# A change to a kernel

A Trainium2 kernel in raw Bass. Each change is traced through the code before it is run; then its result is given, and at the end why.

## The inputs

From the reference program:

~~~python
D_MODEL = 1024
BATCH = 1
SEQ = 256
DEPTH = 1
SSD_EXPAND = 2
SSD_D_INNER = SSD_EXPAND * D_MODEL
SSD_HEAD_DIM = 64
SSD_HEADS = SSD_D_INNER // SSD_HEAD_DIM
SSD_GROUPS = 4
SSD_HEADS_PER_GROUP = SSD_HEADS // SSD_GROUPS
SSD_STATE = 128
SSD_CONV = 4
SSD_CHUNK = 128
SSD_CONV_CH = SSD_D_INNER + 2 * SSD_GROUPS * SSD_STATE
SSD_DT_MIN = 0.001
SSD_DT_MAX = 0.1
DA_HEAD_DIM = 64
DA_HEADS = D_MODEL // (2 * DA_HEAD_DIM)
DA_V_DIM = 2 * DA_HEAD_DIM
DA_WIDTH = DA_HEADS * 2 * DA_HEAD_DIM
Q_BLOCK = 128
N_BRANCH = 2
D_FF = 2816
EPS = 1e-6
IN_SIZES = [SSD_D_INNER, SSD_CONV_CH, SSD_HEADS, DA_WIDTH, DA_WIDTH, DA_WIDTH, N_BRANCH * D_MODEL]
D_IN_PROJ = sum(IN_SIZES)
IN_SPLITS = np.cumsum(IN_SIZES)[:-1].tolist()
ROPE_THETA = 10000.0
BLOCK = 128
HEAD_DIM = 64
SWA_HEADS = 8
SWA_KV_HEADS = 2
SWA_GROUP = SWA_HEADS // SWA_KV_HEADS
WINDOW = 128
MLA_HEADS = 8
MLA_NOPE_DIM = 64
MLA_ROPE_DIM = 32
MLA_V_DIM = 64
MLA_QK_DIM = MLA_NOPE_DIM + MLA_ROPE_DIM
def setup_inputs(seed=0):
    out = dict(first_inputs(seed))
    for name, value in second_inputs(seed + 1).items():
        if name != "x":
            out[name + "_2"] = value
    return out
def setup_inputs(seed=0):
    import zlib
    import numpy as np
    out = dict(_drawn_inputs(seed))
    spreads = {}
    factors = {'gate_b': 8.0,
     'ssd_conv_b': 3.617,
     'ffn2_post_g': 3.24,
     'mix_norm_g_2': 8.0,
     'swa_sinks_2': 61.656,
     'q_norm_g_2': 8.0,
     'kv_norm_g_2': 8.0,
     'ffn_norm_g_2': 5.275,
     'final_norm_g_2': 8.237}
    for name, (base, spread) in spreads.items():
        noise = np.random.default_rng([zlib.crc32(name.encode()), seed]).standard_normal(out[name].shape)
        drawn = base * np.exp(spread * noise) if base else spread * noise
        out[name] = __import__('jax').numpy.asarray(drawn.astype(out[name].dtype))
    for name, factor in factors.items():
        out[name] = (out[name] * factor).astype(out[name].dtype)
    return out
~~~

## The kernel

This version passes the check below. Parts that the changes do not touch are left out, as marked.

~~~python
import math
from contextlib import ExitStack
import numpy as np
import concourse.bass as bass
from concourse import mybir
ALU = mybir.AluOpType
ACT = mybir.ActivationFunctionType
AX = mybir.AxisListType
F32 = mybir.dt.float32
F32R = mybir.dt.float32r
BF16 = mybir.dt.bfloat16
P = 128
D = 1024
KD = D // P
NT = 2
# ... lines 16 to 19 left out
HIDE = -1e30
SSD_INNER, SSD_GROUPS, SSD_HEADS, SSD_P, SSD_N = 2048, 4, 32, 64, 128
HPG = SSD_HEADS // SSD_GROUPS
# ... lines 23 to 27 left out
SWA_HEADS, SWA_KV, HD = 8, 2, 64
MLA_HEADS, NOPE, ROPE, MLA_V = 8, 64, 32, 64
MLA_QK = NOPE + ROPE
Q_RANK, KV_RANK = 384, 256
# ... lines 32 to 64 left out
C_Q = C_DT + SSD_HEADS
# ... lines 66 to 76 left out
WIDTH = {U_XZ + 2: KD * SSD_HEADS}
# ... lines 78 to 102 left out
GC = {}
# ... lines 104 to 108 left out
ROW = dict(dt_bias=0, a_log=32, skip=64, sinks=96)
N_ROWS = ROW["sinks"] + SWA_HEADS
def tables():
    r, c = np.arange(P)[:, None], np.arange(P)[None, :]
    hide = lambda keep: np.where(keep, 0.0, HIDE)
    causal = hide(r >= c)
    near = np.where(r >= c, r - c, -HIDE)
    cols = dict(
        ident=np.eye(P), upto=r <= c, after=r > c,
# ... lines 118 to 124 stand in the diff
        ang = (np.arange(TOK, dtype=np.float32)[:, None] * inv[None, :].astype(np.float32)).astype(np.float32)
        for f, fn in (("cos", np.cos), ("sin", np.sin)):
            t = fn(ang.astype(np.float64)).astype(np.float32)
            cols[f"{f}_{name}"] = t.reshape(NT, P, dim // 2).transpose(1, 0, 2).reshape(P, -1)
    at, n = {}, 0
    for k, v in cols.items():
        at[k] = (n, n + v.shape[1])
        n += v.shape[1]
    return np.concatenate([np.asarray(v, np.float32) for v in cols.values()], 1), at, n
TABLES, T_AT, N_TABLES = tables()
class Steps:
    def __init__(self, eng, sem):
        self.eng, self.sem, self.n = eng, sem, 0
    def inc(self, ins):
        self.n += 1
        ins.then_inc(self.sem, 1)
        return self.n
    def wait(self):
        self.eng.wait_ge(self.sem, self.n)
    def link(self, ins):
        self.inc(ins)
        self.wait()
def program(nc, w, out):
    with ExitStack() as ctx:
        def sb(name, shape, dt=F32):
            return ctx.enter_context(nc.sbuf_tensor(name, shape, dt))
        def sem(name):
            return ctx.enter_context(nc.semaphore(name))
        WL = sb("WL", [P, RING, UNIT], F32R)
        RAW = nc.alloc_sbuf_tensor_at("RAW", [P, RING, UNIT], F32, offset=nc.sbuf_base - 4 * RING * UNIT)
        WH = sb("WH", [P, RING, UNIT], F32R)
        H = sb("H", [P, NT, D])
        XN = sb("XN", [P, NT, D])
        XTH = sb("XTH", [P, KD, TOK], F32R)
        XTL = sb("XTL", [P, KD, TOK], F32R)
        KTH = sb("KTH", [P, 1024], F32R)
        KTL = sb("KTL", [P, 1024], F32R)
        SCAN = nc.alloc_sbuf_tensor_at("SCAN", [P, 2048], F32, offset=nc.sbuf_base - 2 * 4 * 1024)
        BUF1 = sb("BUF1", [P, NT, 2048])
        BUF2 = sb("BUF2", [P, NT, 2048])
        QK = sb("QK", [P, 8, 2, TOK])
        V = sb("V", [P, NT, D])
        GAIN = sb("GAIN", [P, 2048])
        SCR = sb("SCR", [P, 3072])
# ... lines 169 to 176 stand in the diff
        EX = sb("EX", [P, 2, NT, SSD_HEADS])
        SM = sb("SM", [P, 40])
        ACC = ctx.enter_context(nc.psum_tensor("ACC", [P, 4, 512], F32))
        PS = [ACC[:, i, :] for i in range(4)]
        PS += [ctx.enter_context(nc.psum_tensor(f"PS{i}", [P, 512], F32)) for i in range(4, 8)]
        def tab(name):
            return TAB[:, T_AT[name][0]:T_AT[name][1]]
        SUBLN = COLS[:, GC["subln"]:GC["subln"] + 1]
        IDENT, UPTO, AFTER = tab("ident"), tab("upto"), tab("after")
        BT = XN[:, 0, :].rearrange("p (g t) -> p g t", g=SSD_GROUPS)
# ... lines 187 to 194 stand in the diff
        HS = SCR[:, 512:1024].rearrange("p (t c) -> p t c", t=NT)
        TB = SCR[:, 1024:2048]
        MB = SCR[:, 0:2048].rearrange("p (b c) -> p b c", b=4)
        SMAP = SCR[:, 0:768].rearrange("p (m k) -> p m k", m=2)
        ATT = SCR[:, 768:1152]
        PT = SCR[:, 1152:1536]
        SQJ = SCR[:, 1536:1792]
        PROJ = BUF1[:].rearrange("p t c -> p (t c)")[:, 0:NT * PJ].rearrange("p (t c) -> p t c", t=NT)
        QM = SCR[:, 0:1536].rearrange("p (t h c) -> p t h c", t=NT, h=MLA_HEADS)
        KM = SCR[:, 1536:3072].rearrange("p (t h c) -> p t h c", t=NT, h=MLA_HEADS)
# ... lines 205 to 208 left out
        GPRE = SCR[:, 2048:3072]
# ... lines 210 to 212 left out
        raw = [sem(f"weights_loaded{i}") for i in range(RING)]
        w_hi, w_lo, w_used = sem("weights_hi"), sem("weights_lo"), sem("weights_used")
        x_loaded = [sem(f"x_loaded{t}") for t in range(NT)]
        loaded, tab_loaded, stored = sem("loaded"), sem("tables_loaded"), sem("stored")
        lam_loaded = sem("lam_loaded")
        gain_loaded, gpre_loaded, tile_half = map(sem, ("gain_loaded", "pre_gain_loaded", "first_tile_of_pair"))
        chunk_half = sem("chunk_half")
        act_steps, dve_steps, pool_steps = sem("act_steps"), sem("dve_steps"), sem("pool_steps")
        rstd_ok, xn_ok, xn_turned, xt_hi, xt_lo = map(sem, ("rstd_ok", "xn_ok", "xn_turned", "xt_hi", "xt_lo"))
        ident_loaded = sem("ident_loaded")
        swa_half = sem("swa_branch_half")
        gate0_kept = sem("gate0_kept")
        branch_half = sem("branch_half")
        h_turned = sem("hidden_turned")
        gate_ok, h_ready, hT_hi, hT_lo = map(sem, ("gate_ok", "hidden_ready", "hidden_hi", "hidden_lo"))
        y_sq, y_rs, h_done = map(sem, ("y_squares", "y_rstd", "h_done"))
# ... lines 229 to 239 stand in the diff
        lam_dot, lam_exp, lam_ok = map(sem, ("lam_dot", "lam_exp", "lam_ok"))
        scores, s_ready, p_exp, attn_ok, p_turned, p_kept, pv, o_kept, o_sq, o_rs, o_ok = map(
            sem, ("scores", "scores_masked", "probs", "attn_ok", "probs_turned", "probs_kept", "pv", "o_kept",
                  "o_squares", "o_rstd", "o_ok"))
        g_logit, gates_ok, merged, acc_read = map(sem, ("gate_logits", "gates_ok", "merged", "acc_read"))
        proj_kept, lat_rs, lat_ok, lat_turned, lat_hi, lat_lo, q_kept, kv_kept = map(
            sem, ("proj_kept", "lat_rstd", "lat_ok", "lat_turned", "lat_hi", "lat_lo", "q_kept", "kv_kept"))
        swa_roped, kdup_ok, swa_turned, swa_kept, mla_roped, kcat_ok, g2_kept, mla_turned, mla_kept = map(
            sem, ("swa_roped", "kdup_ok", "swa_turned", "swa_kept", "mla_roped", "kcat_ok", "gate2_kept",
                  "mla_turned", "mla_kept"))
        sc2, s2_ready, p2_exp, p2_turned, p2_kept, pv2, o2_kept, gates2 = map(
            sem, ("scores2", "scores2_masked", "probs2", "probs2_turned", "probs2_kept", "pv2", "o2_kept", "gates2"))
# ... lines 252 to 270 left out
        def _(sp):
            def load(c, src, wide, at=0, total=None):
                s = slot(c)
                rows = src.shape[0] // P
# ... lines 275 to 277 left out
                sp.dma_start(RAW[:, s, 0:rows * total].rearrange("p (k c) -> p k c", c=total)[:, :, at:at + wide],
# ... lines 279 to 287 left out
            def ffn_loads(u0, gate, up, down):
                for n, (kind, j) in enumerate(FF):
                    if kind == "d":
                        load(u0 + n, down[j * 256:(j + 1) * 256, :], D)
                    else:
                        gate_up(u0 + n, "ab".index(kind), j, gate, up)
                    if u0 == U_FFN1 and n == 0:
                        sp.dma_start(H[:, 1, :], x_in[:, 1, :]).then_inc(x_loaded[1], 16)
                    if u0 == U_FFN1 and n == 1:
                        sp.dma_start(TAB[:, P:], w["tables"][:, P:]).then_inc(tab_loaded, 16)
                        sp.dma_start(COLS[:], w["cols"]).then_inc(loaded, 16)
                        sp.dma_start(ROWS[:], w["rows"].partition_broadcast(P)).then_inc(loaded, 16)
# ... lines 300 to 310 left out
            sp.dma_start(IDENT, w["tables"][:, 0:P]).then_inc(ident_loaded, 16)
# ... lines 312 to 342 left out
        def _(act):
            own = Steps(act, act_steps)
            splits = iter(range(U_END))
            def split_hi():
# ... lines 347 to 351 left out
                nc.scalar.activation(WH[:, s, 0:n], RAW[:, s, 0:n], ACT.Copy).then_inc(w_hi, 1)
            def rsqrt(dst, src, n, signal, eps_scale=1.0 / D):
                own.wait()
                own.link(nc.scalar.activation(dst, src, ACT.Ln, scale=eps_scale, bias=EPS))
                nc.scalar.activation(dst, dst, ACT.Exp, scale=-0.5).then_inc(signal, 1)
# ... lines 357 to 359 left out
            def h_rstd(n, t):
# ... lines 361 to 367 left out
                nc.scalar.activation(RS[:, t:t + 1], RS[:, t:t + 1], ACT.Exp, scale=-0.5).then_inc(rstd_ok, 1)
            def xn_hi(n, t):
                for q in range(2):
                    act.wait_ge(xn_turned, 4 * n + 2 * t + q + 1)
                    nc.scalar.activation(XTH[:, 4 * q:4 * q + 4, t * P:(t + 1) * P],
                                         PS[6 + q][:].rearrange("p (k c) -> p k c", k=4), ACT.Copy).then_inc(xt_hi, 1)
            def chunk_tile(a, b, t):
                act.wait_ge(w_used, b + 1) if t else act.wait_ge(chunk_half, CHUNK[a] + 1)
            def ffn(f, u0):
                n0 = FF_STEPS * f
                def hidden_hi(j):
                    act.wait_ge(h_turned, n0 + j + 1)
                    nc.scalar.activation(KTH[:, half_of(j)], PS[6][:], ACT.Copy).then_inc(hT_hi, 1)
# ... lines 381 to 398 left out
            def y_rstd(m, unit, t, half):
# ... lines 400 to 405 left out
                nc.scalar.activation(RS[:, 8 + t:9 + t], RS[:, 8 + t:9 + t], ACT.Exp, scale=-0.5,
                                     bias=math.log(0.5) if half else 0.0).then_inc(y_rs, 1)
# ... lines 408 to 424 left out
            def kt_hi(n, prev_unit, scale=1.0):
                act.wait_ge(k_turned, n + 1)
                act.wait_ge(w_used, prev_unit)
                nc.scalar.activation(KTH[:, half_of(n)], PS[7][:], ACT.Copy, scale=scale).then_inc(k_hi, 1)
            def products(n0, u0, n, scale=1.0, turned=False):
                for j in range(n):
                    if j or not turned:
                        if j == 2:
                            act.wait_ge(tile_half, HALF[u0])
                        kt_hi(n0 + j, u0 + j - 1, scale)
# ... lines 435 to 449 left out
            def z_silu(n, a, b):
                for t in range(NT):
                    chunk_tile(a, b, t)
                    nc.scalar.activation(BUF2[:, t, n * 512:(n + 1) * 512], PS[4 + t][:], ACT.Silu).then_inc(z_kept, 1)
            for m, (kind, n, h) in enumerate(XZ):
                c = U_XZ + m
                if kind == "x":
                    act.wait_ge(w_used, c + 1)
                    if n:
                        act.wait_ge(conv_silu, n)
                    for f in range(2):
                        j = 2 * n + f
                        tap = GC["conv_w"] + 3 * XBC_TILES + j
                        ins = nc.scalar.activation(CONV[:, f * TOK:(f + 1) * TOK],
                                                   PS[n % 2][:, f * TOK:(f + 1) * TOK], ACT.Identity,
                                                   scale=COLS[:, tap:tap + 1],
                                                   bias=COLS[:, GC["conv_b"] + j:GC["conv_b"] + j + 1])
# ... lines 467 to 469 left out
                    if n < 8:
                        if n:
                            act.wait_ge(x_turned, n)
                        nc.scalar.activation(XSIL, CONV, ACT.Silu).then_inc(conv_silu, 1)
                    else:
                        nc.scalar.activation(BC[:, (n - 8) * 512:(n - 7) * 512], CONV, ACT.Silu).then_inc(conv_silu, 1)
                elif kind == "z":
# ... lines 477 to 482 stand in the diff
                    act.wait_ge(dt_abs, 1)
                    own.wait()
                    nc.scalar.activation(DT[:, 1, :], DT[:, 1, :], ACT.Exp).then_inc(dt_exp, 1)
                    act.wait_ge(lam_dot, 1)
                    nc.scalar.activation(SM[:, 36:38], SM[:, 36:38], ACT.Exp).then_inc(lam_exp, 1)
                    nc.scalar.preload_act_table(ACT.Silu)
                    z_silu(0, U_XZ, U_XZ + 1)
            ln_exp()
            act.wait_ge(cums_neg, 1)
            nc.scalar.activation(EX[:].rearrange("p a t h -> p (a t h)"), PS[3][:, 0:128], ACT.Exp).then_inc(cums_exp, 1)
            def qkv(u):
                n = u - U_QKV
                split_hi()
                if n == 13:
                    for t in range(NT):
                        chunk_tile(U_GATE0, U_GATE0 + 1, t)
                        nc.scalar.activation(BUF1[:, t, 0:512], PS[gate_bank(0, t)][:], ACT.Copy).then_inc(gate0_kept, 1)
                elif n == 12:
                    pass
                elif n < 8:
                    act.wait_ge(w_used, u + 1)
                    nc.scalar.activation(QK[:, 2 * (n % 4):2 * (n % 4) + 2, n // 4, :],
                                         PS[5 - n % 2][:].rearrange("p (f t) -> p f t", f=2),
                                         ACT.Copy).then_inc(qkv_kept, 1)
                elif n % 2:
                    for t in range(NT):
                        chunk_tile(u - 1, u, t)
                        nc.scalar.activation(V[:, t, (n - 9) * 256:(n - 7) * 256], PS[v_bank(n // 2 - 4, t)][:],
                                             ACT.Copy).then_inc(qkv_kept, 1)
            qkv(U_QKV)
            u = U_QKV + 1
# ... lines 514 to 526 stand in the diff
                    n = r - 1
                    if n % 2 == 0:
                        act.wait_ge(ssd_st, n + 1)
                        nc.scalar.activation(STATE, PS[6][:], ACT.Copy).then_inc(state_ok, 1)
                    act.wait_ge(y_gated, n + 1)
                    act.wait_ge(ssd_m, min(r + 1, 8)) if r < 8 else None
                    own.inc(nc.scalar.activation(T1, Y, ACT.Square, accum_out=SS[:, 4:5]))
                    rsqrt(RS[:, 4:5], SS[:, 4:5], n + 1, y_rms, 1.0 / GW)
                for _u in range(beside(r)):
                    qkv(u)
                    u += 1
            kt_hi(0, 0)
            for h in range(9):
                if h:
                    act.wait_ge(p_turned, h)
                    nc.scalar.activation(PT, PS[6][:, 0:384], ACT.Copy).then_inc(p_kept, 1)
                if h < 8:
# ... lines 544 to 547 left out
                    for m in range(2):
                        for i, ks in enumerate((slice(0, P), slice(P, 3 * P))):
                            n = 2 * i + m
                            ins = nc.scalar.activation(SMAP[:, m, ks], SMAP[:, m, ks], ACT.Exp, scale=0.125,
                                                       bias=SM[:, 4 + n:5 + n], accum_out=SM[:, 8 + n:9 + n])
                            if i == 0:
                                own.inc(ins)
                        ins.then_inc(p_exp, 1)
                if h:
                    act.wait_ge(o_kept, h)
                    for i in range(NT):
                        own.wait()
                        own.inc(nc.scalar.activation(SQJ[:, i * P:(i + 1) * P], XN[:, i, (h - 1) * P:h * P], ACT.Square,
# ... lines 561 to 579 left out
            for q in range(6):
                split_hi()
                if q % 2:
                    for t in range(NT):
                        chunk_tile(U_IN2 + q - 1, U_IN2 + q, t)
                        nc.scalar.activation(PROJ[:, t, q // 2 * IN2_W:(q // 2 + 1) * IN2_W],
                                             PS[in2_bank(q // 2, t)][:, 0:IN2_W], ACT.Copy).then_inc(proj_kept, 1)
                if q == 3:
                    own.wait()
                    act.wait_ge(proj_kept, 4)
                    for t in range(NT):
                        own.inc(nc.scalar.activation(XN[:, t, 0:Q_RANK], PROJ[:, t, LAT0:LAT0 + Q_RANK], ACT.Square,
                                                     scale=Q_RANK ** -0.5, accum_out=SS[:, t:t + 1]))
                        own.inc(nc.scalar.activation(XN[:, t, Q_RANK:Q_RANK + KV_RANK],
                                                     PROJ[:, t, LAT0 + Q_RANK:KR0], ACT.Square,
                                                     scale=KV_RANK ** -0.5, accum_out=SS[:, 2 + t:3 + t]))
                    rsqrt(RS[:, 0:4], SS[:, 0:4], 1, lat_rs, 1.0)
            def g2(n):
                split_hi()
                if n % 2:
                    for t in range(NT):
                        chunk_tile(g2_unit(n - 1), g2_unit(n), t)
                        nc.scalar.activation(BUF2[:, t, n // 2 * 512:(n // 2 + 1) * 512], PS[t][:],
                                             ACT.Copy).then_inc(g2_kept, 1)
            for j in range(3):
                act.wait_ge(lat_turned, 1 + j // 2)
                ins = nc.scalar.activation(KTH[:, j * TOK:(j + 1) * TOK],
                                           PS[6 + j // 2][:, (j % 2) * TOK:(j % 2 + 1) * TOK], ACT.Copy,
                                           scale=COLS[:, GC["q_lat"] + j:GC["q_lat"] + j + 1])
# ... lines 609 to 611 left out
            def swa_keep(r):
                act.wait_ge(swa_turned, r + 1)
                dst = GAIN[:, r * 512:(r + 1) * 512]
                nc.scalar.activation(dst, PS[(6, 4, 6)[r]][:], ACT.Copy).then_inc(swa_kept, 1)
# ... lines 616 to 623 left out
            for j in range(2):
                ins = nc.scalar.activation(KTH[:, j * TOK:(j + 1) * TOK], PS[7][:, j * TOK:(j + 1) * TOK], ACT.Copy,
                                           scale=COLS[:, GC["kv_lat"] + j:GC["kv_lat"] + j + 1])
# ... lines 627 to 633 left out
            for b in range(4):
                nc.scalar.activation(V[:, b // 2, (b % 2) * 512:(b % 2 + 1) * 512], PS[2 + b][:],
                                     ACT.Copy).then_inc(kv_kept, 1)
            for r in range(9):
                if r == 8:
                    kt_hi(16, U_OSWA - 1)
                if r < 8:
                    act.wait_ge(mla_turned, r + 1)
                    nc.scalar.activation(QK[0:MLA_QK, r, :, :], PS[7][0:MLA_QK, :].rearrange("p (a t) -> p a t", a=2),
                                         ACT.Copy).then_inc(mla_kept, 1)
                if r:
                    for a in range(2):
                        act.wait_ge(p2_turned, 2 * (r - 1) + a + 1)
                        nc.scalar.activation(PT2[a], PS[4 + a][:, 0:384], ACT.Copy).then_inc(p2_kept, 1)
                if r < 6:
                    g2(2 + r)
                if r < 8:
                    for a in range(2):
                        act.wait_ge(s2_ready, 2 * r + a + 1)
                        scale = (HD ** -0.5, MLA_QK ** -0.5)[a]
                        for i in range(NT):
                            p = SC[a][:, i * P:i * P + P * (i + 1)]
                            ins = nc.scalar.activation(p, p, ACT.Exp, scale=scale, bias=SM[:, 2 * a + i:2 * a + i + 1],
                                                       accum_out=SM[:, 4 + 2 * a + i:5 + 2 * a + i])
                            if a == 0 or i == 0:
                                own.inc(ins)
                        if a == 0:
                            ins = nc.scalar.activation(SM[:, 8:10], SM[:, 0:2], ACT.Exp,
                                                       bias=ROWS[:, ROW["sinks"] + r:ROW["sinks"] + r + 1])
# ... lines 663 to 683 left out
        def _(pool):
            def gain(name, n=1):
                pool.dma_start(GAIN[:, 0:n * D], w[name].partition_broadcast(P)).then_inc(gain_loaded, 16)
            def pre_gain(name):
                pool.dma_start(GPRE, w[name].partition_broadcast(P)).then_inc(gpre_loaded, 16)
            pre_gain("ffn1_pre_g")
            gain("ffn1_post_g")
            pool.wait_ge(xn_ok, 4)
            pre_gain("mix_pre_g")
            pool.wait_ge(h_done, NT)
# ... lines 694 to 712 stand in the diff
                nc.gpsimd.tensor_tensor(Y.rearrange("p (h c) -> p h c", h=HPG),
                                        BUF1[:, c, g * GW:(g + 1) * GW].rearrange("p (h c) -> p h c", h=HPG),
                                        skip.unsqueeze(2).to_broadcast([P, HPG, SSD_P]), ALU.mult).then_inc(skip_ok, 1)
            pool.wait_ge(ys_ok, 8)
            gain("gate_b", 2)
            pre_gain("ffn2_pre_g")
            pool.wait_ge(g_logit, 8)
# ... lines 720 to 725 left out
            for t in range(NT):
                ins = nc.gpsimd.tensor_copy(
                    KDUP[:, t], PROJ[:, t, KA0:VA0].rearrange("p (j c) -> p j c", j=SWA_KV).unsqueeze(2)
                    .to_broadcast([P, SWA_KV, 2, HD]))
# ... lines 730 to 735 left out
        def _(dve):
            own = Steps(dve, dve_steps)
            tt, ts, stt = nc.vector.tensor_tensor, nc.vector.tensor_scalar, nc.vector.scalar_tensor_tensor
            splits = iter(range(U_END))
            def split_lo():
# ... lines 741 to 745 left out
                tt(WL[:, s, 0:n], RAW[:, s, 0:n], WH[:, s, 0:n].bitcast(F32), ALU.subtract).then_inc(w_lo, 1)
            def xn(n, t):
                dve.wait_ge(rstd_ok, NT * n + t + 1)
                dve.wait_ge(gpre_loaded, 16 * (n + 1))
                for q in range(2):
                    a = slice(q * 512, (q + 1) * 512)
                    stt(XN[:, t, a], H[:, t, a], RS[:, t:t + 1], GPRE[:, a], ALU.mult, ALU.mult).then_inc(xn_ok, 1)
            def xn_lo(n, t):
                for q in range(2):
                    dve.wait_ge(xt_hi, 4 * n + 2 * t + q + 1)
                    a = (slice(None), slice(4 * q, 4 * q + 4), slice(t * P, (t + 1) * P))
                    tt(XTL[a], PS[6 + q][:].rearrange("p (k c) -> p k c", k=4), XTH[a].bitcast(F32),
                       ALU.subtract).then_inc(xt_lo, 1)
            def ffn(f, u0):
                n0 = FF_STEPS * f
                def hidden_lo(j):
                    dve.wait_ge(hT_hi, n0 + j + 1)
                    tt(KTL[:, half_of(j)], PS[6][:], KTH[:, half_of(j)].bitcast(F32), ALU.subtract).then_inc(hT_lo, 1)
                for j in range(FF_STEPS):
# ... lines 765 to 769 left out
                    for t in range(NT):
                        dve.wait_ge(gate_ok, 2 * (n0 + j) + t + 1)
                        tt(HS[:, t, :], PS[4 + t][:, 256:512], SG[:, t, :], ALU.mult).then_inc(h_ready, 1)
# ... lines 773 to 780 left out
            def y_gain(m, unit, t):
# ... lines 782 to 784 left out
                own.inc(tt(TB,
                           ACC[:, 2 * t:2 * t + 2, :].rearrange("p b c -> p (b c)"), GAIN[:, 0:D], ALU.mult))
            def residual(m, t):
                dve.wait_ge(y_rs, NT * post_no[m] + t + 1)
                own.wait()
                stt(H[:, t, :], TB, RS[:, 8 + t:9 + t], H[:, t, :],
                    ALU.mult, ALU.add).then_inc(h_done, 1)
            def add_h(m, unit, t):
                dve.wait_ge(tile_half, HALF[unit - 1]) if t == 0 else dve.wait_ge(w_used, unit + 1)
                for h in range(2):
                    s = H[:, t, h * 512:(h + 1) * 512]
                    ins = tt(s, PS[2 * t + h][:], s, ALU.add)
                    ins.then_inc(h_done, 1) if h else own.inc(ins)
# ... lines 798 to 818 left out
            def kt_lo(n, scale=None):
                dve.wait_ge(k_hi, n + 1)
                if scale is None:
                    ins = tt(KTL[:, half_of(n)], PS[7][:], KTH[:, half_of(n)].bitcast(F32), ALU.subtract)
                else:
                    ins = stt(KTL[:, half_of(n)], PS[7][:], scale, KTH[:, half_of(n)].bitcast(F32), ALU.mult, ALU.subtract)
# ... lines 825 to 827 left out
            def products(n0, u0, n, scale=None, turned=False):
                for j in range(n):
                    if j or not turned:
                        kt_lo(n0 + j, scale)
# ... lines 832 to 838 left out
            xn(0, 0)
            xn_lo(0, 0)
            split_lo()
            xn(0, 1)
            split_lo()
            xn_lo(0, 1)
            split_lo()
# ... lines 846 to 853 stand in the diff
            def x_keep(m):
                dve.wait_ge(x_turned, m + 1)
                nc.vector.tensor_copy(
                    BUF1[:, :, m * 256:(m + 1) * 256].rearrange("p t (f c) -> p f t c", f=2),
                    PS[6 + m % 2][:].rearrange("p (f t c) -> p f t c", f=2, t=NT)).then_inc(x_kept, 1)
            def step_sizes(c):
                dve.wait_ge(w_used, U_XZ + 3)
                bias = ROWS[:, ROW["dt_bias"]:ROW["dt_bias"] + 32].unsqueeze(1).to_broadcast([P, NT, 32])
                tt(DT[:, 0, :].rearrange("p (t h) -> p t h", t=NT),
                   PS[2][:].rearrange("p (t c) -> p t c", t=NT)[:, :, 0:32], bias, ALU.add).then_inc(dt_raw, 1)
                dve.wait_ge(dt_raw, 1)
                stt(DT[:, 1, :], DT[:, 0, :], -1.0, DT[:, 0, :], ALU.mult, ALU.min).then_inc(dt_abs, 1)
                own.link(ts(DT[:, 0, :], DT[:, 0, :], 0.0, None, ALU.max))
                dve.wait_ge(lam_loaded, 16)
                lam = XDT[:, 0:256].rearrange("p (a b c) -> p a b c", a=2, b=2)
                T1L = T1[:, 0:128].rearrange("p (a c) -> p a c", a=2)
                own.link(tt(T1L, lam[:, :, 0, :], lam[:, :, 1, :], ALU.mult))
                nc.vector.tensor_reduce(SM[:, 36:38], T1L, AX.X, ALU.add).then_inc(lam_dot, 1)
                split_lo()
                dve.wait_ge(dt_exp, 1)
                e, y, z, q = DT[:, 1, :], DT[:, 2, :], DT[:, 3, :], DT[:, 4, :]
                own.link(ts(y, e, 2.0, None, ALU.add))
                own.link(nc.vector.reciprocal(y, y))
                own.link(tt(y, y, e, ALU.mult))
                own.link(tt(z, y, y, ALU.mult))
                own.link(ts(q, z, 1.0 / 15, None, ALU.mult))
                for d in (13, 11, 9, 7, 5, 3):
                    own.link(stt(q, q, 1.0 / d, z, ALU.add, ALU.mult))
                own.link(stt(q, q, 1.0, y, ALU.add, ALU.mult))
                own.link(stt(DT[:, 2, :], q, 2.0, DT[:, 0, :], ALU.mult, ALU.add))
                stt(DT[:, 3, :].rearrange("p (t h) -> p t h", t=NT), DT[:, 2, :].rearrange("p (t h) -> p t h", t=NT), -1.0,
                    DT[:, 5, 0:32].unsqueeze(1).to_broadcast([P, NT, 32]), ALU.mult, ALU.mult).then_inc(a_ok, 1)
                dve.wait_ge(lam_exp, 1)
                own.link(tt(SM[:, 38:39], SM[:, 37:38], SM[:, 36:37], ALU.subtract))
                ts(SM[:, 39:40], SM[:, 38:39], -LAM_INIT, None, ALU.add).then_inc(lam_ok, 1)
                dve.wait_ge(lam_ok, 1)
                own.link(ts(ROWS[:, ROW["dt_bias"]:ROW["dt_bias"] + 8], ROWS[:, ROW["sinks"]:ROW["sinks"] + 8], -1.0, None, ALU.mult))
            for m, (kind, n, h) in enumerate(XZ):
                c = U_XZ + m
                if kind == "dt":
                    step_sizes(c)
                    continue
                if kind == "x":
                    dve.wait_ge(conv_1, n + 1)
                    for back in (1, 2, 3):
                        for f in range(2):
                            j = GC["conv_w"] + (CONV_K - 1 - back) * XBC_TILES + 2 * n + f
                            dst = CONV[:, f * TOK + back:(f + 1) * TOK]
                            ins = stt(dst, PS[n % 2][:, f * TOK:(f + 1) * TOK - back], COLS[:, j:j + 1], dst,
# ... lines 903 to 905 left out
                            else:
                                own.inc(ins)
                        if back < 3:
                            own.wait()
                    if 1 <= n <= 8:
                        x_keep(n - 1)
                split_lo()
            dve.wait_ge(x_turned, 9)
            nc.vector.tensor_copy(B0, PS[6][:]).then_inc(x_kept, 1)
            dve.wait_ge(cums, 1)
            ts(DT[:, 4, :].rearrange("p (t h) -> p t h", t=NT),
               PS[3][:, 0:64].rearrange("p (t h) -> p t h", t=NT), -1.0, None, ALU.mult).then_inc(cums_neg, 1)
            dve.wait_ge(cums_exp, 1)
            dve.wait_ge(gain_loaded, 32)
            def by_head(ap):
                return ap.rearrange("p (h c) -> p h c", h=HPG)
            def heads_bc(ap):
                return ap.unsqueeze(2).to_broadcast([P, HPG, SSD_P])
            split_lo()
            for r in range(9):
                if r < 8:
                    g, c = divmod(r, 2)
                    xs = BUF1[:, c, g * GW:(g + 1) * GW]
                    hs = slice(c * 32 + g * HPG, c * 32 + (g + 1) * HPG)
                    if r:
                        dve.wait_ge(ssd_y, r)
                    own.link(tt(by_head(XDT), by_head(xs), heads_bc(DT[:, 2, hs]), ALU.mult))
                    if c == 0:
                        tt(by_head(XDEC), by_head(XDT), heads_bc(EX[:, 1, c, g * HPG:(g + 1) * HPG]),
                           ALU.mult).then_inc(xdec_ok, 1)
                if r:
# ... lines 937 to 939 left out
                    dve.wait_ge(ssd_y, r)
                    own.link(tt(Y, PS[3][:], Y, ALU.add))
                    if c:
                        dve.wait_ge(ssd_st, r)
                        own.link(tt(by_head(T1), by_head(PS[6][:]),
                                    heads_bc(EX[:, 0, c, g * HPG:(g + 1) * HPG]), ALU.mult))
                        own.link(tt(Y, Y, T1, ALU.add))
# ... lines 947 to 958 stand in the diff
                else:
                    def g0(n):
                        return n // 2
                for _u in range(beside(r)):
                    split_lo()
            kt_lo(0)
            slopes = [2.0 ** (-8.0 * (h + 1) / DA_HEADS) for h in range(DA_HEADS)]
# ... lines 966 to 970 left out
            for h in range(9):
                if h < 8:
# ... lines 973 to 978 left out
                    for m in range(2):
                        own.inc(stt(SMAP[:, m, :], tab("dist"), f, PS[4 + m][:, 0:384], ALU.mult, ALU.add))
                    own.wait()
                    own.inc(nc.vector.tensor_reduce(SM[:, 0:2], SMAP[:, :, 0:P], AX.X, ALU.max))
                    own.link(nc.vector.tensor_reduce(SM[:, 2:4], SMAP[:, :, P:3 * P], AX.X, ALU.max))
                    ts(SM[:, 4:8], SM[:, 0:4], -0.125, None, ALU.mult).then_inc(s_ready, 1)
# ... lines 985 to 988 left out
                if h < 8:
                    dve.wait_ge(p_exp, 2 * (h + 1))
                    own.link(nc.vector.reciprocal(SM[:, 12:16], SM[:, 8:12]))
                    own.link(ts(SM[:, 16:20], SM[:, 12:16], SM[:, 39:40], None, ALU.mult))
                    if h:
                        dve.wait_ge(p_turned, h)
                    own.inc(ts(ATT[:, 0:P], SMAP[:, 0, 0:P], SM[:, 12:13], None, ALU.mult))
                    own.link(ts(ATT[:, P:3 * P], SMAP[:, 0, P:3 * P], SM[:, 14:15], None, ALU.mult))
                    own.inc(stt(ATT[:, 0:P], SMAP[:, 1, 0:P], SM[:, 17:18], ATT[:, 0:P], ALU.mult, ALU.add))
                    stt(ATT[:, P:3 * P], SMAP[:, 1, P:3 * P], SM[:, 19:20], ATT[:, P:3 * P], ALU.mult,
# ... lines 999 to 1003 left out
            tt(o4, o4, RS[:].unsqueeze(2).to_broadcast([P, 16, P]), ALU.mult).then_inc(o_ok, 1)
            dve.wait_ge(gain_loaded, 48)
            def first_merge(gates, b, signal):
                t, cols = b // 2, slice((b % 2) * 512, (b % 2 + 1) * 512)
                tt(V[:, t, cols], PS[b][:], gates[:, t, cols], ALU.mult).then_inc(signal, 1)
            def second_merge(m, gates, unit):
                def product(b):
                    g = slice(D + (b % 2) * 512, D + (b % 2) * 512 + 512)
                    own.inc(tt(MB[:, b, :], PS[b][:], gates[:, b // 2, g], ALU.mult))
                def add(b):
                    v = V[:, b // 2, (b % 2) * 512:(b % 2 + 1) * 512]
                    tt(v, v, MB[:, b, :], ALU.add).then_inc(merged, 1)
# ... lines 1016 to 1054 left out
            def rope(x, cos, sin, heads, half, signal):
# ... lines 1056 to 1067 left out
                tt(x2, x2, t[2], ALU.add).then_inc(signal, 1)
# ... lines 1069 to 1110 left out
            for r in range(9):
                if r == 8:
                    kt_lo(16)
                if r < 8:
                    for a in range(2):
# ... lines 1116 to 1130 left out
                        else:
                            ts(SM[:, 2:4], SM[:, 22:24], -MLA_QK ** -0.5, None, ALU.mult).then_inc(s2_ready, 1)
# ... lines 1133 to 1164 left out
            for t in range(NT):
                dve.wait_ge(rstd_ok, NT * 5 + t + 1)
                stt(XN[:, t, :], H[:, t, :], RS[:, t:t + 1], GAIN[:, 0:D], ALU.mult, ALU.mult).then_inc(out_ok, 1)
        @block.tensor
        def _(pe):
            mm = nc.tensor.matmul
# ... lines 1171 to 1256 left out
            def rows(c, first, last, banks=0, half=0, by_tile=None, tile_free=None):
# ... lines 1258 to 1307 left out
            def turn_tile(n, src, k0, t):
                pe.wait_ge(k_lo, n)
                for k in range(4):
                    ins = nc.tensor.transpose(PS[7][:, k * P:(k + 1) * P], src[:, t, (k0 + k) * P:(k0 + k + 1) * P],
                                              IDENT)
                ins.then_inc(k_turned, 1)
            def pair_rows(u, i, t, half, first, last):
# ... lines 1315 to 1325 left out
                elif i:
# ... lines 1327 to 1340 left out
            def turn_rows(n, src, k0):
                if n:
                    pe.wait_ge(k_lo, n)
                for k in range(2):
                    for t in range(NT):
                        ins = nc.tensor.transpose(PS[7][:, k * TOK + t * P:k * TOK + (t + 1) * P],
                                                  src[:, t, (k0 + k) * P:(k0 + k + 1) * P], IDENT)
# ... lines 1348 to 1352 left out
            def turn_x(n):
                pe.wait_ge(conv_silu, n + 1)
                if n >= 2:
                    pe.wait_ge(x_kept, n - 1)
                for f in range(2):
                    for t in range(NT):
                        ins = nc.tensor.transpose(PS[6 + n % 2][:, f * TOK + t * P:f * TOK + (t + 1) * P],
                                                  XSIL[:, f * TOK + t * P:f * TOK + (t + 1) * P], IDENT)
                ins.then_inc(x_turned, 1)
            for m, (kind, n, h) in enumerate(XZ):
                c = U_XZ + m
                if kind == "x":
# ... lines 1365 to 1369 left out
                elif kind == "dt":
                    narrow(c, 2, SSD_HEADS)
                elif n and h:
                    second_half(c, (4, 5))
                elif n:
                    first_half(c, (4, 5), lambda t: pe.wait_ge(z_kept, 2 * n - 1 + t))
                if (kind, n, h) == ("z", 1, 1):
# ... lines 1377 to 1385 stand in the diff
                    for g in range(SSD_GROUPS):
                        ins = nc.tensor.transpose(PS[6][:, g * P:(g + 1) * P], BT[:, g, 0:P], IDENT)
                    ins.then_inc(x_turned, 1)
            def qkv(u):
                n = u - U_QKV
                if n < 8:
                    pe.wait_ge(z_kept, 8) if n < 2 else pe.wait_ge(qkv_kept, n - 1)
                    channels(u, 5 - n % 2)
                elif n % 2 == 0:
                    v = n // 2 - 4
                    first_half(u, (v_bank(v, 0), v_bank(v, 1)), lambda t: pe.wait_ge(qkv_kept, ((7, 8), (8, 9))[v][t]))
# ... lines 1397 to 1403 stand in the diff
            for r in range(9):
# ... lines 1405 to 1420 stand in the diff
                    if n:
                        pe.wait_ge(y_gated, n)
                    pe.wait_ge(cums_exp, 1)
                    pe.wait_ge(cums_neg, 1)
                    if c == 0:
                        pe.wait_ge(xdec_ok, n // 2 + 1)
                        mm(PS[6][:], B0[:, g * P:(g + 1) * P], XDEC, start=True, stop=True).then_inc(ssd_st, 1)
                    else:
                        pe.wait_ge(state_ok, n // 2 + 1)
# ... lines 1430 to 1436 stand in the diff
                    if u < U_GATE0:
                        qkv(u)
                    elif u == U_GATE0:
                        first_half(u, (4, 7), lambda t: pe.wait_ge(qkv_kept, 10 + t))
                    else:
                        second_half(u, (4, 7))
                    u += 1
            pe.wait_ge(gate0_kept, 2)
            pe.wait_ge(qkv_kept, 12)
            turn_rows(0, BUF2, 0)
            for h in range(9):
                if h:
# ... lines 1449 to 1451 left out
                    for b in range(3):
                        ins = nc.tensor.transpose(PS[6][:, b * P:(b + 1) * P], ATT[:, b * P:(b + 1) * P], IDENT)
                    ins.then_inc(p_turned, 1)
                if h < 8:
                    if h:
                        pe.wait_ge(s_ready, h)
                    for m in range(2):
                        ms = slice(m * 64, (m + 1) * 64)
                        mm(PS[4 + m][:, 0:P], QK[ms, h, 0, 0:P], QK[ms, h, 1, 0:P], start=True, stop=True)
                        ins = mm(PS[4 + m][:, P:3 * P], QK[ms, h, 0, P:TOK], QK[ms, h, 1, :], start=True, stop=True)
                    ins.then_inc(scores, 1)
                if h:
                    pe.wait_ge(p_kept, h)
                    vs = slice((h - 1) * P, h * P)
                    mm(PS[6][:, 0:P], PT[:, 0:P], V[:, 0, vs], start=True, stop=True)
                    mm(PS[6][:, P:2 * P], PT[:, P:2 * P], V[:, 0, vs], start=True, stop=False)
                    mm(PS[6][:, P:2 * P], PT[:, 2 * P:3 * P], V[:, 1, vs], start=False, stop=True).then_inc(pv, 1)
                if h < 8:
# ... lines 1470 to 1476 left out
                    rows(U_SSDW + h, h == 0, h == 7, half=h % 2)
            for n in range(1, 4):
                if n == 1:
                    pe.wait_ge(s_ready, 8)
                elif n == 2:
# ... lines 1482 to 1549 left out
            for r in range(9):
# ... lines 1551 to 1567 left out
                def score(a, qt, kt, r):
# ... lines 1569 to 1571 left out
                    mm(PS[2 + a][:, P:3 * P], qt[:, P:TOK], kt[:, :], start=True, stop=True).then_inc(sc2, 1)
# ... lines 1573 to 1620 left out
def kernel(**inputs):
# ... lines 1622 to 1628 left out
    rows = [v[k][0] for k in ("ssd_dt_bias", "ssd_A_log", "ssd_D", "swa_sinks_2")]
# ... lines 1630 to 1644 left out
~~~

## The check

Each version is built for the chip and then run in the instruction-level simulator with its race detector on. The run must end, and the outputs must be finite and agree with the reference within bounds. A version can fail by a data race, a semaphore race, a deadlock, NaN or inf, wrong values, a read of memory that it has not written, or a refusal by the build. The simulator fills memory that was never written with NaN and refuses most reads of bytes that still belong to an earlier tile. The race detector takes semaphore waits and drains, with what follows from them, as order. Queue order serves between TensorE's matmuls and transposes, except in the row-tile case below; on another engine it does not order a compute instruction's write after an earlier compute instruction's read, whatever the distance. It also counts as data races, when nothing orders them, two engines on one PSUM bank and 32-partition quadrant, reads included; two matmuls from different row tiles of one tiling mode into one bank and quadrant; and two Pool instructions in which different Q7 cores both read or both write the same 16 partitions, the cores being counted from each operand's start partition. A wait on an engine's compute instruction covers its earlier compute instructions. Most reads of SBUF or PSUM bytes last written under another tensor's name are refused, padding included.

## Change 1, to the kernel above

~~~diff
--- before.py
+++ after.py
@@ -118,7 +118,6 @@
         swa=np.concatenate([causal, hide(c > r), causal], 1),
         mla=np.concatenate([causal, np.zeros((P, P)), causal], 1),
         dist=np.concatenate([near, P + r - c, near], 1),
-        causal_t=hide(r <= c),
     )
     for name, dim in (("a", HD), ("b", ROPE)):
         inv = np.float32(10000.0) ** (-np.arange(0, dim, 2, dtype=np.float32) / np.float32(dim))
@@ -169,8 +168,9 @@
         COLS = sb("COLS", [P, N_COLS])
         ROWS = sb("ROWS", [P, N_ROWS])
         TAB = sb("TAB", [P, N_TABLES])
-        ID16 = sb("ID16", [P, P], BF16)
-        MASK16 = sb("MASK16", [P, 4, P], BF16)
+        CBM = sb("CBM", [P, P])
+        CUMT = sb("CUMT", [2 * SSD_HEADS, P])
+        cum_rows = nc.dram_tensor("cum_rows", (2 * SSD_HEADS, P), F32, kind="Internal").ap()
         SS = sb("SS", [P, 16])
         RS = sb("RS", [P, 16])
         DT = sb("DT", [P, 6, 64])
@@ -187,8 +187,7 @@
         CT = XN[:, 1, :].rearrange("p (g t) -> p g t", g=SSD_GROUPS)
         CONV = SCR[:, 0:512]
         XSIL = SCR[:, 512:1024]
-        E = SCR[:, 0:1024].rearrange("p (h l) -> p h l", h=HPG)
-        AB = SCR[:, 1024:2048].rearrange("p (h l) -> p h l", h=HPG)
+        DECAY = [SCR[:, 1024 * n:1024 * (n + 1)].rearrange("p (h l) -> p h l", h=HPG) for n in (1, 0)]
         XDT, XDEC, STATE, Y = (SCAN[:, 512 * n:512 * n + 512] for n in range(4))
         T1, B0 = SCR[:, 2048:2560], SCR[:, 2560:3072]
         SG = SCR[:, 0:512].rearrange("p (t c) -> p t c", t=NT)
@@ -229,11 +228,13 @@
         out_ok = sem("out_ok")
         conv_1, conv_done, conv_silu, x_turned, x_kept = map(
             sem, ("conv_first_tap", "conv_done", "conv_silu", "x_turned", "x_kept"))
-        consts16, dt_raw, z_kept, qkv_kept = map(sem, ("consts16", "dt_raw", "z_kept", "qkv_kept"))
+        dt_raw, z_kept, qkv_kept = map(sem, ("dt_raw", "z_kept", "qkv_kept"))
+        cum_kept, cum_stored, cum_spread = sem("cum_rows_kept"), sem("cum_rows_stored"), [
+            sem(f"cum_rows_spread{n}") for n in range(2)]
         dt_abs, dt_exp, a_ok, cums, cums_exp, cums_neg = map(
             sem, ("dt_abs", "dt_exp", "a_ok", "cums", "cums_exp", "cums_neg"))
-        ab_ok, ssd_mm, ssd_cb, ssd_e, ssd_m, xdec_ok, ssd_y, ssd_st = map(
-            sem, ("a_spread", "ssd_sums", "ssd_cb", "ssd_decay", "ssd_mix", "ssd_xdec", "ssd_y", "ssd_state"))
+        ssd_cb, ssd_cbm, ssd_e, ssd_m, xdec_ok, ssd_y, ssd_st = map(
+            sem, ("ssd_cb", "ssd_cb_masked", "ssd_decay", "ssd_mix", "ssd_xdec", "ssd_y", "ssd_state"))
         state_ok, skip_ok, y_read, y_gated, y_rms, ys_ok = map(
             sem, ("state_ok", "skip_ok", "y_read", "y_gated", "y_rms", "ys_ok"))
         k_turned, k_hi, k_lo = map(sem, ("k_turned", "k_hi", "k_lo"))
@@ -477,6 +478,9 @@
                     split_hi()
                     if n and h:
                         z_silu(n, c - 3, c)
+                    if (n, h) == (1, 1):
+                        act.wait_ge(cums, 1)
+                        nc.scalar.activation(CUMT[:], PS[3][0:2 * SSD_HEADS, P:2 * P], ACT.Copy).then_inc(cum_kept, 1)
                 else:
                     split_hi()
                     own.inc(nc.scalar.activation(DT[:, 5, 0:32], ROWS[:, ROW["a_log"]:ROW["a_log"] + 32], ACT.Exp))
@@ -514,13 +518,10 @@
             for r in range(9):
                 if r < 8:
                     g, c = divmod(r, 2)
-                    act.wait_ge(ssd_mm, r + 1)
-                    if r:
-                        act.wait_ge(ssd_y, r)
-                    else:
-                        act.wait_ge(x_kept, 9)
+                    act.wait_ge(cum_spread[r % 2], 16 * (r // 2 + 1))
+                    E = DECAY[r % 2]
                     for e in range(HPG):
-                        ins = nc.scalar.activation(E[:, e, :], PS[e // 4][:, (e % 4) * P:(e % 4 + 1) * P], ACT.Exp,
+                        ins = nc.scalar.activation(E[:, e, :], E[:, e, :], ACT.Exp,
                                                    bias=DT[:, 4, c * 32 + g * HPG + e:c * 32 + g * HPG + e + 1])
                     ins.then_inc(ssd_e, 1)
                 if r:
@@ -694,19 +695,25 @@
             gain("ssd_norm_g", 2)
             pool.dma_start(XDT[:, 0:256], w["lam"].partition_broadcast(P)).then_inc(lam_loaded, 16)
             pool.wait_ge(loaded, 32)
-            pool.wait_ge(a_ok, 1)
-            def spread_a(r):
+            pool.wait_ge(cum_kept, 1)
+            pool.dma_start(cum_rows, CUMT[:]).then_inc(cum_stored, 16)
+            pool.wait_ge(cum_stored, 16)
+            def spread_cum(r):
                 g, c = divmod(r, 2)
-                if r:
-                    pool.wait_ge(ssd_mm, r)
-                a = DT[:, 3, c * 32 + g * HPG:c * 32 + (g + 1) * HPG]
-                nc.gpsimd.tensor_copy(AB, a.unsqueeze(2).to_broadcast([P, HPG, P])).then_inc(ab_ok, 1)
+                if r == 1:
+                    pool.wait_ge(conv_silu, 12)
+                    pool.wait_ge(x_turned, 9)
+                elif r:
+                    pool.wait_ge(ssd_y, r - 1)
+                rows = cum_rows[c * 32 + g * HPG:c * 32 + (g + 1) * HPG, :].rearrange("h l -> (h l)")
+                pool.dma_start(DECAY[r % 2].rearrange("p h l -> p (h l)"),
+                               rows.partition_broadcast(P)).then_inc(cum_spread[r % 2], 16)
             for r in range(8):
                 g, c = divmod(r, 2)
                 if r == 0:
-                    spread_a(0)
+                    spread_cum(0)
                 if r < 7:
-                    spread_a(r + 1)
+                    spread_cum(r + 1)
                 if r:
                     pool.wait_ge(ys_ok, r)
                 skip = ROWS[:, ROW["skip"] + g * HPG:ROW["skip"] + (g + 1) * HPG]
@@ -846,8 +853,6 @@
             dve.wait_ge(loaded, 32)
             dve.wait_ge(ident_loaded, 16)
             dve.wait_ge(tab_loaded, 16)
-            own.inc(nc.vector.tensor_copy(ID16[:], IDENT))
-            nc.vector.tensor_copy(MASK16[:], tab("causal_t").unsqueeze(1).to_broadcast([P, 4, P])).then_inc(consts16, 1)
             own.link(ts(SUBLN, SUBLN, 1.0 - LAM_INIT, None, ALU.mult))
             ffn(0, U_FFN1)
             boundary(0, U_FFN1 + len(FF) - 1, 1)
@@ -947,12 +952,12 @@
                     zs = BUF2[:, c, g * GW:(g + 1) * GW]
                     tt(Y, Y, zs, ALU.mult).then_inc(y_gated, 1)
                 if r < 8:
+                    dve.wait_ge(ssd_cb, r + 1)
+                    tt(CBM[:], PS[2][:, 0:P], UPTO, ALU.mult).then_inc(ssd_cbm, 1)
+                    dve.wait_ge(ssd_cbm, r + 1)
                     dve.wait_ge(ssd_e, r + 1)
-                    dve.wait_ge(ssd_cb, r + 1)
-                    for b in range(2):
-                        ins = tt(E[:, 4 * b:4 * b + 4, :], E[:, 4 * b:4 * b + 4, :],
-                                 PS[2][:, 0:P].unsqueeze(1).to_broadcast([P, 4, P]), ALU.mult)
-                    ins.then_inc(ssd_m, 1)
+                    E = DECAY[r % 2]
+                    stt(E, E, 1.0, CBM[:].unsqueeze(1).to_broadcast([P, HPG, P]), ALU.min, ALU.mult).then_inc(ssd_m, 1)
                 if r:
                     dve.wait_ge(y_rms, r)
                     stt(zs, Y, RS[:, 4:5], GAIN[:, g0(n) * GW:(g0(n) + 1) * GW], ALU.mult, ALU.mult).then_inc(ys_ok, 1)
@@ -1377,9 +1382,9 @@
                     pe.wait_ge(a_ok, 1)
                     for k, tri in enumerate((UPTO, AFTER)):
                         for v in range(NT):
-                            ins = mm(PS[3][:, k * 64 + v * 32:k * 64 + (v + 1) * 32], tri, DT[:, 3, v * 32:(v + 1) * 32],
-                                     start=True, stop=True)
-                    ins.then_inc(cums, 1)
+                            mm(PS[3][:, k * 64 + v * 32:k * 64 + (v + 1) * 32], tri, DT[:, 3, v * 32:(v + 1) * 32],
+                               start=True, stop=True)
+                    mm(PS[3][0:2 * SSD_HEADS, P:2 * P], DT[:, 3, :], UPTO, start=True, stop=True).then_inc(cums, 1)
                 if (kind, n, h) == ("x", 11, 0):
                     pe.wait_ge(conv_silu, 10)
                     pe.wait_ge(x_kept, 7)
@@ -1397,7 +1402,6 @@
                 else:
                     second_half(u, (v_bank(n // 2 - 4, 0), v_bank(n // 2 - 4, 1)))
             qkv(U_QKV)
-            pe.wait_ge(consts16, 1)
             pe.wait_ge(conv_silu, 12)
             pe.wait_ge(z_kept, 8)
             u = U_QKV + 1
@@ -1405,16 +1409,9 @@
                 if r < 8:
                     g, c = divmod(r, 2)
                     if r:
-                        pe.wait_ge(ssd_e, r)
-                        pe.wait_ge(ssd_m, r)
+                        pe.wait_ge(ssd_cbm, r)
                     mm(PS[2][:, 0:P], BT[:, g, c * P:(c + 1) * P], CT[:, g, c * P:(c + 1) * P], start=True,
                        stop=True).then_inc(ssd_cb, 1)
-                    pe.wait_ge(ab_ok, r + 1)
-                    for b in range(2):
-                        mm(PS[b][:], ID16[:], MASK16[:].rearrange("p h l -> p (h l)"), start=True, stop=False)
-                        for e in range(4):
-                            ins = mm(PS[b][:, e * P:(e + 1) * P], AB[:, 4 * b + e, :], UPTO, start=False, stop=e == 3)
-                    ins.then_inc(ssd_mm, 1)
                 if r:
                     n = r - 1
                     g, c = divmod(n, 2)
@@ -1430,7 +1427,7 @@
                         mm(PS[6][:], CT[:, g, P:TOK], STATE, start=True, stop=True).then_inc(ssd_st, 1)
                     pe.wait_ge(ssd_m, r)
                     for e in range(HPG):
-                        ins = mm(PS[3][:, e * SSD_P:(e + 1) * SSD_P], E[:, e, :], XDT[:, e * SSD_P:(e + 1) * SSD_P],
+                        ins = mm(PS[3][:, e * SSD_P:(e + 1) * SSD_P], DECAY[n % 2][:, e, :], XDT[:, e * SSD_P:(e + 1) * SSD_P],
                                  start=True, stop=True)
                     ins.then_inc(ssd_y, 1)
                 for _u in range(beside(r)):
~~~

### Trace

1. Hunks in order.
- Table `causal_t` goes.
- `ID16`, `MASK16` go; `CBM` [128,128], `CUMT` [64,128] and DRAM `cum_rows` (64,128) come.
- `E`, `AB` become `DECAY[0]`=SCR[1024:2048], `DECAY[1]`=SCR[0:1024].
- Semaphores `consts16`, `ab_ok`, `ssd_mm` go; `cum_kept`, `cum_stored`, two `cum_spread`, `ssd_cbm` come.
- ScalarE copies PS[3][0:64,128:256] into `CUMT` at z(1,1).
- ScalarE exp runs in place in `DECAY[r%2]`.
- Pool stores `CUMT` and broadcasts 8 rows per step.
- VectorE drops the bf16 constants.
- VectorE masks C·B into `CBM`, then min and multiply.
- TensorE adds a matmul to PS[3].
- TensorE drops `consts16`, and drops the PS[0]/PS[1] sums.
- The y matmul reads `DECAY[n%2]`.

2. Space and names. Per partition, 256+1024+512 bytes go and 512+512 come, so SBUF shrinks. Two semaphores more, net. `causal_t`, `ID16` and `MASK16` have no other printed use.

3. Arithmetic. `mm(PS[3][0:2 * SSD_HEADS, P:2 * P], DT[:, 3, :], UPTO...)` gives row v*32+h, column l = the sum of a over t<=l. Pool takes rows c*32+g*8 to +8, the indexing of the `DT[:, 4, ...]` bias, which is minus the same sum at partition s. So exp gives exp(cum[l]-cum[s]). `CBM` is PS[2][s,l] times `UPTO` (s<=l). The y matmul contracts over s. These are the old values.

4. Does l<s break it? There the exponent is positive: 128 steps of large dt·A could pass 88 and give +Inf. `stt(E, E, 1.0, CBM..., ALU.min, ALU.mult)` clamps to 1 before multiplying by a zero, so no Inf times 0 arises. For l>=s the exponent is at most rounding above 0, and the clamp costs nothing. An Inf may sit briefly in SBUF but reaches no output.

5. The PS[3] matmul. K=128, M=64, N=128 in one bank. `start=True` clears written-bits, not data, in quadrants 0 and 1; the earlier four matmuls are finished groups, so nothing accumulates afterwards. `cums` now sits on the last matmul. TensorE matmuls complete in order, so it covers all five.

6. Can ScalarE's `CUMT` read of PS[3] meet VectorE's `cums_neg` read of the same bank and quadrants? Both wait on `cums`, which orders neither. VectorE however first passes `dve.wait_ge(x_turned, 9)`. The ninth increment is TensorE's B transpose, after `pe.wait_ge(conv_silu, 10)`. The tenth silu must follow z(1,1) on ScalarE. The `XZ` list is left out, but `z_silu(n, c - 3, c)` puts each z pair after the first three units apart and the pairs share PS[4]/PS[5]. With z and dt in units 0 to 2 and 18 units after, z(1,1) with two later pairs cannot be past unit 12, so at most eight x units precede it. Hence silu ten comes after the copy, and its wait covers the copy. The reads are ordered.

7. Later PS[3] access. The exp of PS[3] is on ScalarE itself, after `cums_neg`. The first y matmul waits `cums_exp` and `cums_neg`; later ones wait `y_gated`, after VectorE's `Y` add.

8. DRAM round trip. Pool waits `cum_kept` 1, stores, then waits `cum_stored` 16 before any broadcast, as the Trainium skill's DMA page demands: only the full completion count orders a read after a DMA's write. Each broadcast fills [128,1024] from 1024 contiguous elements, which matches.

9. First write of `DECAY[0]`. SCR[1024:2048] held `TB`, used by VectorE in the residual. `cum_kept` follows `cums`, which follows `a_ok` on VectorE, after the residual. `DECAY[1]` covers `CONV` and `XSIL`: `conv_silu` 12 covers the last `CONV` read and `x_turned` 9 the last `XSIL` transpose.

10. Reuse. Broadcast r=2 waits `ssd_y` 1, after the n=0 matmuls read `DECAY[0]`; r=3 waits `ssd_y` 2; r=7 waits `ssd_y` 6, after n=5. Each parity has its own semaphore: r=0 and 2 wait 16 and 32, and r=6 waits 64. Broadcast r+2 cannot be issued until `ssd_y` r+1 has passed through ScalarE's wait for r, so no count can be met by a mixture.

11. Removed waits on Pool. Waiting `ssd_mm` also ordered the skip product, which reads `BUF1` with no wait of its own for r=0. Who orders `x_keep` before it now? `spread_cum(1)` comes first and waits `x_turned` 9; TensorE gave that after `pe.wait_ge(x_kept, 7)`. So channels 0 to 1791 are written; g=0 needs 0 to 511, and g=2 ends at 1535. g=3 needs the eighth keep, and its step r=6 waits `ys_ok` 6, later on VectorE. Ordered. `Y`'s r=0 write follows the whole first part through the same chain.

12. Removed waits on TensorE. PS[2] is rewritten after `ssd_cbm` r, the only remaining reader; r=0 follows `a_ok`, after VectorE read dt from PS[2]. PS[6] for n=0 waits `xdec_ok`, after the `B0` copy; odd n waits `state_ok`; even n>0 waits `y_gated`. `consts16` also covered the tables, but `a_ok` from VectorE follows `tab_loaded`.

13. Removed waits on ScalarE. `x_kept` 9, `ssd_y` and `ssd_mm` guarded PS[0]/PS[1] and the shared `E`; the new exp touches only its DECAY slot, just broadcast. Bias `DT[:, 4]` is covered by `cums_neg`, waited before `cums_exp`. PS[0]/PS[1] now keep only convolution readers, ended by `conv_silu` 12, which TensorE waits for.

14. `CBM` reuse on VectorE. Queue order does not protect its rewrite from the previous `stt` read. At step r VectorE first waits `ssd_y` r, given after TensorE waited `ssd_m` r, the `stt`'s own increment. The write-then-read has `dve.wait_ge(ssd_cbm, r + 1)`. One PSUM input only; both SBUF inputs start at partition 0.

15. Deadlock? For r=0: broadcast 0, exp, `ssd_cb` 1, `CBM`, `ssd_m` 1. TensorE r=1 gives `ssd_y` 1, which frees broadcast 2 in Pool's r=1. Skip r=1 waits `ys_ok` 1, which needs `ssd_e` 2 and broadcast 1, issued already. At r=4, Pool waits `ssd_y` 4, then `ys_ok` 4; VectorE's step 4 needs `ssd_e` 5 from broadcast 4, issued in Pool's r=3. Pool's r=7 issues no broadcast. ScalarE's `cums` wait at z(1,1) holds nothing TensorE needs before that matmul. No cycle.

16. After the phase, SMAP, ATT and PT overwrite SCR[0:1536]; VectorE has waited `ssd_y` 8, and ScalarE's PT follows it through `p_turned`.

17. Weighing. No fault was found. The riskiest new access is the ScalarE read of PS[3] beside `cums_neg`, closed by `dve.wait_ge(x_turned, 9)` with `pe.wait_ge(conv_silu, 10)`. Remaining doubt lies in overflow to Inf before the clamp and in left-out lines. The forecast is a pass.

Verdict before the run: it passes the check (chance of passing: 83 in 100).

### Result

The version produced NaN or inf.

~~~text
NonfiniteError: dt.float32@SCR_set+1152:[[3072, 128], [1, 128]]_acted has 971 nonfinite elements, 5.926513671875%
~~~

## Trying a fix

Step 4 saw this Inf but wrongly called it harmless. `SCR_set+1152` is 1024+128: head 1 of `DECAY[0]`, [128,128], as ScalarE's Exp wrote it; 971 elements overflowed and were refused before `ALU.min`. The exponent must be capped ahead of Exp; one VectorE instruction per broadcast serves both slots.

~~~diff
--- before.py
+++ after.py
@@ -230,4 +230,5 @@
             sem, ("conv_first_tap", "conv_done", "conv_silu", "x_turned", "x_kept"))
         dt_raw, z_kept, qkv_kept = map(sem, ("dt_raw", "z_kept", "qkv_kept"))
+        cum_capped = sem("cum_rows_capped")
         cum_kept, cum_stored, cum_spread = sem("cum_rows_kept"), sem("cum_rows_stored"), [
             sem(f"cum_rows_spread{n}") for n in range(2)]
@@ -519,8 +520,8 @@
                 if r < 8:
                     g, c = divmod(r, 2)
-                    act.wait_ge(cum_spread[r % 2], 16 * (r // 2 + 1))
+                    act.wait_ge(cum_capped, r + 1)
                     E = DECAY[r % 2]
                     for e in range(HPG):
-                        ins = nc.scalar.activation(E[:, e, :], E[:, e, :], ACT.Exp,
+                        ins = nc.scalar.activation(E[:, e, :], E[:, e, :], ACT.Exp, scale=-1.0,
                                                    bias=DT[:, 4, c * 32 + g * HPG + e:c * 32 + g * HPG + e + 1])
                     ins.then_inc(ssd_e, 1)
@@ -933,4 +934,8 @@
                     xs = BUF1[:, c, g * GW:(g + 1) * GW]
                     hs = slice(c * 32 + g * HPG, c * 32 + (g + 1) * HPG)
+                    E = DECAY[r % 2]
+                    dve.wait_ge(cum_spread[r % 2], 16 * (r // 2 + 1))
+                    stt(E, E, -1.0, DT[:, 4, hs].unsqueeze(2).to_broadcast([P, HPG, P]),
+                        ALU.mult, ALU.max).then_inc(cum_capped, 1)
                     if r:
                         dve.wait_ge(ssd_y, r)
~~~

VectorE stores max(-cum[l], -cum[s]); Exp with scale -1 and bias -cum[s] then sees min(cum[l], cum[s]) - cum[s], never above zero. `cums_exp` already covers VectorE's read of `DT[:, 4]`. `cum_capped` passes the broadcast's completion to ScalarE. Broadcast r needs nothing from VectorE's step r, so no cycle appears. The risks are one more semaphore and faults in left-out lines that the Inf hid; a pass is likely. Chance of passing: 85 in 100.

The patched version passed the check.

The run confirms that capping the exponent ahead of Exp removes the overflow; no chip ran the patched version. The patch cures the fault and keeps the change's DRAM broadcast. It adds an order: the exp of step r now follows the whole of VectorE's step r-1, with its `ys_ok` and `split_lo`. Before the patch the exp's own wait named only the broadcast, but from r=2 on ScalarE's step r-1 had already waited `ssd_m` r, so there the new order is at most with what VectorE does after that. The later `ALU.min` with 1.0 is left almost without work.

## Why change 1 failed

The check lists NaN or inf as a failure of its own, and its message refuses an activation result inside `SCR`, so here an activation's result must be finite when it is made, whatever a later instruction does with it. Before the change `causal_t` put `HIDE` into the PSUM sums where l<s, so exp gave 0 there.

On a chip the clamp would likely have made Inf into 1 and then 0, so only the checker objects; not run.

The trace in hindsight. Step 4 found the place and drew the wrong conclusion. "An Inf may sit briefly in SBUF but reaches no output" assumed that only outputs are examined.

The printed code showed the order: `ins = nc.scalar.activation(E[:, e, :], E[:, e, :], ACT.Exp,` writes its result to SBUF before `stt(E, E, 1.0, CBM[:]...` runs. With `causal_t=hide(r <= c)` deleted, only the size of the decays, which is left to the data, held the exponent down.

Step 17 named the overflow as doubt but still put it second to a closed PSUM read.

To carry over. Where a change moves a causal mask from before an exp to after it, bound the exponent on the masked side before the exp wherever the data may let it overflow: under a check that refuses a nonfinite activation result, a later min or multiply by zero comes too late.
